# A change to a kernel

A Trainium2 kernel in raw Bass. Each change is traced through the code before it is run; then its result is given, and at the end why.

## The inputs

From the reference program:

~~~python
D_MODEL = 1024
BATCH = 1
SEQ = 512
DEPTH = 1
CHUNK = 64
Q_BLOCK = 128
ROPE_THETA = 10000.0
NORM_EPS = 1e-6
DA_HEADS = 4
DA_QK_DIM = 64
DA_V_DIM = 2 * DA_QK_DIM
DA_WIDTH = DA_HEADS * DA_V_DIM
HG_HEADS = 4
HG_DIM = 128
HG_WIDTH = HG_HEADS * HG_DIM
RW_HEADS = 8
RW_DIM = 64
RW_WIDTH = RW_HEADS * RW_DIM
RW_DECAY_LORA = 64
RW_A_LORA = 64
RW_V_LORA = 32
RW_GATE_LORA = 128
RW_GN_EPS = 64e-5
RW_COLS = (RW_WIDTH, RW_WIDTH, RW_WIDTH, RW_DECAY_LORA, RW_A_LORA, RW_GATE_LORA)
RW_SHIFT_WIDTH = sum(RW_COLS)
RW_SPLIT_IDX = tuple(np.cumsum(RW_COLS)[:-1].tolist())
N_BRANCHES = 3
FFN_HIDDEN = -(-8 * D_MODEL // (3 * 256)) * 256
ADA_WIDTH = 6 * D_MODEL
COL_SIZES = (
    2 * DA_HEADS * DA_QK_DIM, 2 * DA_HEADS * DA_QK_DIM, DA_WIDTH,
    HG_WIDTH, HG_WIDTH, HG_WIDTH, HG_WIDTH,
    RW_SHIFT_WIDTH,
    N_BRANCHES * D_MODEL,
)
IN_COLS = sum(COL_SIZES)
SPLIT_IDX = tuple(np.cumsum(COL_SIZES)[:-1].tolist())
~~~

The reference program's inputs, by name, type and shape:

~~~text
x: float32 [1, 512, 1024]
c: float32 [1, 1024]
positions: int32 [1, 512]
ada_w: float32 [1, 1024, 6144]
ada_b: float32 [1, 6144]
norm_mix_w: float32 [1, 1024]
norm_ffn_w: float32 [1, 1024]
w_in: float32 [1, 1024, 8448]
da_lambda: float32 [1, 4, 64]
da_subln_w: float32 [1, 128]
hg_lb: float32 [1, 512]
hg_norm_w: float32 [1, 128]
rw_mu: float32 [1, 1792]
rw_w0: float32 [1, 512]
rw_w2: float32 [1, 64, 512]
rw_a0: float32 [1, 512]
rw_a2: float32 [1, 64, 512]
rw_g2: float32 [1, 128, 512]
rw_k_k: float32 [1, 512]
rw_k_a: float32 [1, 512]
rw_r_k: float32 [1, 8, 64]
rw_gn_w: float32 [1, 512]
rw_gn_b: float32 [1, 512]
rw_v0: float32 [0, 512]
rw_v1: float32 [0, 512, 32]
rw_v2: float32 [0, 32, 512]
w_branch_a: float32 [1, 512, 1024]
w_branch_b: float32 [1, 512, 1024]
w_branch_c: float32 [1, 512, 1024]
w_out: float32 [1, 1024, 1024]
ffn_w_in: float32 [1, 1024, 5632]
ffn_w_out: float32 [1, 2816, 1024]
final_norm_w: float32 [1024]
~~~

## The kernel

This version passes the check below. Parts that the changes do not touch are left out, as marked.

~~~python
from contextlib import ExitStack
import concourse.bass as bass
from concourse import mybir
F32 = mybir.dt.float32
F32R = mybir.dt.float32r
U8 = mybir.dt.uint8
I32 = mybir.dt.int32
ALU = mybir.AluOpType
ACT = mybir.ActivationFunctionType
AX_X = mybir.AxisListType.X
P = 128
D = 1024
T = 512
KC = D // P
TB = T // P
# ... lines 16 to 23 left out
LEVELS = 7
RW_LEVELS = 6
PAIRS = T // P
DA_Q, DA_K, DA_V, HG_F, HG_I, HG_Q, HG_G, RW_U, GATES = 0, 512, 1024, 1536, 2048, 2560, 3072, 3584, 5376
# ... lines 28 to 30 left out
C_ID, C_PERM, C_ONES, C_BLK, C_MASK, C_MA, C_MB, C_ID64 = 0, 128, 256, 384, 512, 768, 896, 1024
C_FREQ, C_EPS, C_GEPS, C_HPI, C_SEL, C_SELT = 1088, 1089, 1090, 1091, 1092, 1124
NCONST = C_SELT + 512
EARLY = [
    [("rw lora", 2), ("rw kk", 2), ("rw kn", 4)] + [(("rw sums", n), 4) for n in range(3)]
    + [("rw pro", 2)] + [(("rw lev", i), 1) for i in range(1, RW_LEVELS - 1)]
# ... lines 37 to 49 stand in the diff
        end = total + sum(n for _, n in places)
        for name, n in places:
            if name == place:
                return number, total, end
            total += n
    raise KeyError(place)
def panels_before(part):
    parts = early_parts()
    return parts[part][0] if part < len(parts) else N_EARLY // 2
ADA = (0, 4, 1, 5, 2, 6, 3, 7) + tuple(range(12, 20)) + tuple(range(8, 12)) + tuple(range(20, 24))
RAW = 3
RING = 2
BANKS = 8
def panel_stream(w_in, ada_w, wbr, w_out, f_in, f_out):
    def stationary(w, col, kc=KC):
        return w.rearrange("(k p) n -> p k n", p=P)[:, 0:kc, col:col + 256]
    def moving(w, half, col):
        return w.rearrange("(k p) n -> p k n", p=P)[:, 4 * half:4 * half + 4, col:col + 512]
    out = [("ada", stationary(ada_w, 256 * n)) for n in ADA[:8]]
    late = [("ada", stationary(ada_w, 256 * n)) for n in ADA[8:]]
    for n in range(7):
# ... lines 71 to 84 stand in the diff
        out.append(("w", stationary(f_in, 256 * j)))
        if late:
            out.append(late.pop(0))
        out.append(("w", stationary(f_in, FFN + 256 * j)))
    fo = f_out.rearrange("(k p) n -> p k n", p=P)
    out += [("w", fo[:, 2 * j:2 * j + 2, :]) for j in range(FFN // 256)]
    assert not late
    return out
class Banks:
    def __init__(self):
        self.of, self.count, self.next, self.used = {}, [0] * BANKS, 0, BANKS
    def rotate(self, n):
        self.used, self.next = n, 0
    def add(self, *name, bank=None):
        if bank is None:
            bank = self.next
            self.next = (bank + 1) % self.used
        self.of[name] = (bank, self.count[bank])
        self.count[bank] += 1
def bank_plan():
    b = Banks()
    b.add("vectors")
    for q in range(4):
        b.add("ada", q)
        b.add("ada", 4 + q)
        b.add("h", 0, 2 * q)
# ... lines 111 to 121 stand in the diff
    for n in range(7):
        b.add("rw", 2 * n)
        b.add("rw", 2 * n + 1)
        late_ada()
# ... lines 126 to 135 left out
    def inverse_start(n):
        b.add("rw v", n)
        for ab in range(2):
            for g in range(2):
                b.add("rw sc", n, ab, g)
# ... lines 141 to 145 left out
    def level(n, i):
        if i < RW_LEVELS - 1:
            b.add("rw p", n, i)
        b.add("rw pt", n, i)
# ... lines 150 to 153 left out
    for c in range(PAIRS):
        last = c == PAIRS - 1
        b.add("rw kb", c, 0)
        b.add("rw o", c, bank=4 + c % 2)
# ... lines 158 to 186 left out
    for tb in range(TB):
        b.add("hg v", tb, bank=4 + tb)
    early(1)
    b.rotate(6)
    for lev in range(LEVELS + 1):
        for c in range(TB):
            b.add("hg sc", lev, c)
    for c in range(TB):
        b.add("hg tok", c)
# ... lines 196 to 198 left out
    for h in range(4):
        b.add("hg ss", h)
    b.rotate(8)
# ... lines 202 to 222 stand in the diff
            for m in range(2):
                b.add("branch", j, g, m)
    for n in range(2):
        for tb in range(TB):
# ... lines 227 to 229 left out
    for j in range(FFN // 256):
        for which in range(2):
            for m in range(2):
                b.add("ffn", j, which, m)
            if which == 0:
                late_ada()
    for tb in range(TB):
        for n in range(2):
            b.add("down", tb, n)
    assert not late
    return b
# ... lines 241 to 249 stand in the diff
    for j in range(FFN // 256):
        ends += [("bank", ("ffn", j, which, 1)) for which in range(2)]
    ends += [("down k", 2 * j + 2) for j in range(FFN // 256)]
    return ends
def build(nc, x, ada_w, w_in, wba, wbb, wbc, w_out, f_in, f_out, w2, a2, g2,
          vecs, consts, levels, gate_b, final_w, lam, positions, out):
    panels = panel_stream(w_in, ada_w, (wba, wbb, wbc), w_out, f_in, f_out)
    plan = bank_plan()
    with ExitStack() as ctx:
# ... lines 259 to 265 left out
        cst = sb("cst", [P, NCONST])
        lev_mask = sb("lev_mask", [P, 2 * LEVELS + 1, P], U8)
# ... lines 268 to 274 left out
        gate_row = sb("gate_row", [P, 2, D])
        ada_acc = sb("ada_acc", [P, 2, 2, 256])
        stage = gate_row[:, 1, :].rearrange("p (s t) -> p s t", s=2)
        early_out = nc.dram_tensor("early_out", (N_EARLY, P, T), F32, kind="Internal").ap()
# ... lines 279 to 287 left out
        x_in = at("x_in", 0, [P, TB, D])
        x_norm = at("x_norm", 16, [P, TB, D])
        h_tmp = at("h_tmp", 32, [P, 2, T])
        lev_f32 = at("lev_f32", 40, [P, 2 * LEVELS + 1, P])
# ... lines 292 to 314 left out
        UV = [[at(f"UV{p}{ab}", 24 + 4 * p + 2 * ab, [P, T]) for ab in range(2)] for p in range(2)]
        SC = [[at(f"SC{p}{ab}", 40 + 8 * p + 4 * ab, [P, 8, P]) for ab in range(2)] for p in range(2)]
# ... lines 317 to 336 left out
        qk = at("qk", 48, [P, 2, 4, T])
        v_tok = at("v_tok", 64, [P, TB, T])
        cos_sin = gate_row[:, 0, :].rearrange("p (s t) -> p s t", s=2)
        rot = at("rot", 76, [P, 4, T])
# ... lines 341 to 348 left out
        sg = [at("sg0", 0, [P, 3, 2, T]), at("sg1", 48, [P, 3, 2, T])]
# ... lines 350 to 363 left out
        bank_full = [ctx.enter_context(nc.semaphore(f"bank{b}_full")) for b in range(BANKS)]
        bank_free = [ctx.enter_context(nc.semaphore(f"bank{b}_free")) for b in range(BANKS)]
# ... lines 366 to 377 left out
        s_da_lo = sem("da_lo")
# ... lines 379 to 449 left out
        s_gates_in = [sem("gates_in0"), sem("gates_in1")]
# ... lines 451 to 465 left out
        def full(*use):
            bank, k = plan.of[use]
            return bank_full[bank], k + 1
        def free_sem(*use):
            return bank_free[plan.of[use][0]]
        def freed(*use):
            bank, k = plan.of[use]
            return bank_free[bank], k + 1
        weights = [n for n, (kind, _) in enumerate(panels) if kind == "w"]
        ends = panel_ends()
        assert len(ends) == len(weights)
        def slot_released(eng, m):
# ... lines 478 to 480 left out
            else:
                eng.wait_ge({"panel used": s_panel_used, "down k": s_down_k}[kind], what)
# ... lines 483 to 490 left out
        def split_by(place):
            number, part, end_ = stretch(place)
# ... lines 493 to 510 left out
        HALF = (slice(0, 64), slice(64, 128))
# ... lines 512 to 520 left out
        def _(sp):
            sp.dma_start(vrow[:, :], vecs).then_inc(s_vectors_in, 16)
            sp.dma_start(cst[:, :], consts).then_inc(s_constants_in, 16)
            for n, (kind, src) in enumerate(panels):
# ... lines 525 to 530 left out
        def _(pool):
# ... lines 532 to 535 left out
            def gate_bias(g):
                pool.dma_start(gate_row[:, g, :], gate_b[3 * D * g + 2 * D:3 * D * g + 3 * D].rearrange(
                    "(a n) -> a n", a=1).to_broadcast([P, D])).then_inc(s_gate_bias_in, 16)
# ... lines 539 to 544 left out
            for rows in HALF:
                nc.gpsimd.tensor_copy(lev64[rows, :, :], lev_f32[rows, 0:2 * RW_LEVELS, rows]).then_inc(s_masks, 1)
# ... lines 547 to 552 left out
            def reload(dst, u, n, arrived):
                pool.wait_ge(*spilled(u + n - 2))
                pool.wait_ge(*spilled(u + n - 1))
                pool.dma_start(dst, early_out[u:u + n].rearrange("u p t -> p u t")).then_inc(arrived, 16)
            for c in range(PAIRS):
                if c >= 2:
                    pool.wait_ge(*full("rw o", c - 2))
                for ab in range(2):
                    nc.gpsimd.memset(UV[c % 2][ab][HALF[1 - ab], :], 0.0).then_inc(s_rw_zero, 1)
                    pool.wait_ge(s_rw_zero, up(s_rw_zero))
            pool.wait_ge(*full("rw o", PAIRS - 1))
            reload(Z[:, :, :], E_Z, 4, s_z_in)
            reload(Hg[:, :, :], E_HG, 4, s_hg_in)
            pool.wait_ge(*freed("rw bv", 3))
            reload(Hq[:, :, :], E_HQ, 4, s_hq_in)
            pool.wait_ge(s_hg_k_left, 1)
            pool.wait_ge(*full("hg o", TB - 1))
# ... lines 570 to 583 stand in the diff
            pool.wait_ge(s_x1_ready, 2 * TB)
            pool.dma_start(final_row[:, :], final_w.rearrange("(a n) -> a n", a=1).to_broadcast([P, D])
# ... lines 586 to 591 left out
        def _(act):
            do = nc.scalar.activation
            split_next = [0]
            def split_hi():
                m = split_next[0]
                split_next[0] += 1
                if m >= len(weights):
                    return
                src = loaded(act, weights[m])
                if m >= RING:
                    slot_released(act, m - RING)
                do(whi[:, m % RING, 0:src.shape[1]], src, ACT.Copy).then_inc(s_panel_hi, 1)
                act.wait_ge(s_panel_hi, up(s_panel_hi))
            evicted = [0]
            def early(place):
                for part in early_parts()[:stretch(place)[1]]:
                    u = evicted[0]
                    if part[1] != u or not part[5]:
                        continue
                    evicted[0] += 1
                    act.wait_ge(*full("early", u))
                    if u >= 2:
                        act.wait_ge(*spilled(u - 2))
                    do(stage[:, u % 2, :], bank_of("early", u)[:, :], ACT.Copy).then_inc(free_sem("early", u), 1)
                    act.wait_ge(*freed("early", u))
                    act.dma_start(early_out[u], stage[:, u % 2, :]).then_inc(s_spilled[u % 2], 16)
                while split_next[0] < split_by(place):
                    split_hi()
            def norm(k, src, dst):
                for tb in range(TB):
# ... lines 622 to 627 left out
                    do(col(RSTD + tb), col(SS + tb), ACT.Sqrt, scale=1.0 / D, bias=cst[:, C_EPS:C_EPS + 1])\
# ... lines 629 to 695 left out
            def take_values(n):
                act.wait_ge(*full("rw v", n))
                ps = bank_of("rw v", n)
                do(UV[n % 2][0][HALF[0], :], ps[HALF[0], :], ACT.Copy).then_inc(s_rw_values, 1)
                act.wait_ge(s_rw_values, up(s_rw_values))
                do(UV[n % 2][1][HALF[1], :], ps[HALF[1], :], ACT.Copy).then_inc(free_sem("rw v", n), 1)
# ... lines 702 to 724 left out
            def take_u(c, ab):
                new = HALF[1 - ab]
# ... lines 727 to 737 left out
            for i in range(1, RW_LEVELS):
                take_t(0, i)
                if i < RW_LEVELS - 1:
                    early(("rw lev", i))
# ... lines 742 to 783 left out
            for c in range(4):
                act.wait_ge(*full("rw var", c))
                ps = bank_of("rw var", c)
                do(epi[:, c, :], ps[:, :], ACT.Ln, scale=1.0 / 64, bias=cst[:, C_GEPS:C_GEPS + 1])\
                    .then_inc(free_sem("rw var", c), 1)
                act.wait_ge(*freed("rw var", c))
# ... lines 790 to 799 stand in the diff
            act.wait_ge(s_hg_neg_abs, 1)
            do(q_lev[:, :, :], Hk[:, :, :], ACT.Exp).then_inc(s_act_step, 1)
# ... lines 802 to 807 left out
            split_hi()
# ... lines 809 to 821 left out
            for i in range(LEVELS):
# ... lines 823 to 827 left out
                early(("hg sc", i + 1))
            act.wait_ge(s_hg_lev, LEVELS)
            do(Z[:, :, :], Hb[:, :, :], ACT.Exp).then_inc(s_hg_e_b, 1)
            act.wait_ge(s_hg_e_b, up(s_hg_e_b))
            early("hg past")
            early("hg left")
# ... lines 834 to 836 left out
            for c in range(TB):
                early(("hg tok", c))
                act.wait_ge(*full("hg tok", c))
                ps = bank_of("hg tok", c)
                do(k_tok[:, :], ps[:, :], ACT.Copy).then_inc(free_sem("hg tok", c), 1)
                act.wait_ge(*freed("hg tok", c))
# ... lines 843 to 849 left out
            early("hg ss")
            for h in range(4):
                act.wait_ge(*full("hg ss", h))
                ps = bank_of("hg ss", h)
# ... lines 854 to 868 stand in the diff
                do(v_tok[:, tb, :], ps[:, :], ACT.Copy).then_inc(free_sem("da v", tb), 1)
                act.wait_ge(*freed("da v", tb))
# ... lines 871 to 878 stand in the diff
                        if t_ >= 3:
                            act.wait_ge(*full("da pt", t_ - 3))
# ... lines 881 to 884 left out
                if 1 <= t_ <= 4 * TB:
                    n = ((t_ - 1) % TB + 1) * P
                    act.wait_ge(*full("da pt", t_ - 1))
# ... lines 888 to 893 stand in the diff
                    act.wait_ge(*full("da o", h))
                    ps = bank_of("da o", h)
# ... lines 896 to 899 left out
                elif h >= 0 and t_ % 4 == 2:
                    act.wait_ge(*full("da ss", h))
                    ps = bank_of("da ss", h)
                    do(att2[:, :], ps[:, :], ACT.Ln, scale=1.0 / P, bias=cst[:, C_EPS:C_EPS + 1])\
                        .then_inc(free_sem("da ss", h), 1)
                    act.wait_ge(*freed("da ss", h))
                    do(att2[:, :], att2[:, :], ACT.Exp, scale=-0.5).then_inc(s_da_rstd, 1)
                    act.wait_ge(s_da_rstd, up(s_da_rstd))
                h = t_ // 4 - 2
                if h >= 0 and t_ % 4 == 0:
# ... lines 910 to 915 stand in the diff
                split_hi()
                act.wait_ge(s_gates_in[j % 2], 16 * (j // 2 + 1))
                do(sg[j % 2][:, :, :, :], sg[j % 2][:, :, :, :], ACT.Sigmoid).then_inc(s_gated, 1)
# ... lines 919 to 923 left out
            for n in range(4):
                split_hi()
            norm(1, x1, x1_norm)
            for j in range(FFN // 256):
                for which in range(2):
                    split_hi()
# ... lines 930 to 937 left out
            for j in range(FFN // 256):
# ... lines 939 to 944 left out
                split_hi()
            for tb in range(TB):
# ... lines 947 to 949 left out
                do(col(RSTD + tb), col(SS + tb), ACT.Sqrt, scale=1.0 / D, bias=cst[:, C_EPS:C_EPS + 1])\
                    .then_inc(s_rms, 1)
                act.wait_ge(s_rms, up(s_rms))
            assert split_next[0] >= len(weights), (split_next, len(weights))
        @block.vector
        def _(dve):
            v = nc.vector
            stream_next, split_next, taken = [0], [0], [0]
# ... lines 958 to 965 left out
            def ada_sum(n, i):
                src = loaded(dve, i).rearrange("p (k n) -> p k n", k=KC)
                if ADA.index(n) >= 2:
                    dve.wait_ge(*full("ada", ADA[ADA.index(n) - 2]))
                for k in range(KC):
# ... lines 971 to 974 left out
                    elif k < KC - 1:
# ... lines 976 to 982 left out
            def ada_out(n):
                dve.wait_ge(*full("ada", n))
                ps = bank_of("ada", n)
                section = n // 4
                if section in (2, 5):
                    dve.wait_ge(s_gate_bias_in, 16 * (1 + section // 3))
                    row = gate_row[:, section // 3, (n % 4) * 256:(n % 4) * 256 + 256]
                    tt(row, ps[:, 0:256], row, ALU.add).then_inc(free_sem("ada", n), 1)
                    dve.wait_ge(*freed("ada", n))
                else:
                    tt(ada_cols[:, 2 * n:2 * n + 2], ps[:, 0:2], vc[:, V_ADAB + 2 * n:V_ADAB + 2 * n + 2], ALU.add)\
                        .then_inc(free_sem("ada", n), 1)
                    dve.wait_ge(*freed("ada", n))
            def take_panel():
                m = split_next[0]
                split_next[0] += 1
                if m >= len(weights):
                    return
                i = weights[m]
                src = loaded(dve, i)
                dve.wait_ge(s_panel_hi, m + 1)
                n = src.shape[1]
                tt(wlo[:, m % RING, 0:n], src, whi[:, m % RING, 0:n].bitcast(F32), ALU.subtract)\
                    .then_inc(s_panel_taken, 1)
                dve.wait_ge(s_panel_taken, up(s_panel_taken))
                if i + 1 < len(panels) and panels[i + 1][0] == "ada":
                    late_sum(i + 1)
            def late_sum(i):
                ada_sum(ADA[8 + taken[0]], i)
                taken[0] += 1
            def early(place):
                while split_next[0] < split_by(place):
                    take_panel()
# ... lines 1016 to 1077 left out
                        .then_inc(free_sem("rw", b), 1)
# ... lines 1079 to 1149 left out
            def angles(x_):
                dst = ang[:, x_, :]
                if x_:
# ... lines 1153 to 1155 left out
                    ts(ang[:, 2, :], ang[:, 2, :], cst[:, C_FREQ:C_FREQ + 1], ALU.mult).then_inc(s_dve_step, 1)
# ... lines 1157 to 1176 left out
            def begin_inverse(n):
# ... lines 1178 to 1181 left out
                for ab in range(2):
                    for g in range(2):
                        dve.wait_ge(*full("rw sc", n, ab, g))
                        ps = bank_of("rw sc", n, ab, g)
                        mask = cst[:, C_MASK + P * ab:C_MASK + P * ab + P]
                        tt(SC[n % 2][ab][:, 4 * g:4 * g + 4, :], four(ps[:, :]), bcast(mask.unsqueeze(1), P, 4, P), ALU.mult)\
                            .then_inc(free_sem("rw sc", n, ab, g), 1)
                        dve.wait_ge(*freed("rw sc", n, ab, g))
# ... lines 1190 to 1197 left out
            def level(n, i):
# ... lines 1199 to 1203 left out
                dve.wait_ge(*full("rw pt", n, i))
                v.copy_predicated(XT[n % 2][:, :, :], lmask(i, 1), by_chunk(bank_of("rw pt", n, i)[:, :]))\
                    .then_inc(free_sem("rw pt", n, i), 1)
                dve.wait_ge(*freed("rw pt", n, i))
# ... lines 1208 to 1217 left out
            for i in range(1, RW_LEVELS):
                level(0, i)
                if i < RW_LEVELS - 1:
                    early(("rw lev", i))
            for c in range(PAIRS - 1):
                if c == 0:
                    angles(1)
                elif c == 1:
# ... lines 1226 to 1270 left out
            for c in range(4):
                ts(o_rows(c), o_rows(c), vc[:, V_GNW + c:V_GNW + c + 1], ALU.mult, vc[:, V_GNB + c:V_GNB + c + 1], ALU.add)\
# ... lines 1273 to 1278 stand in the diff
                dve.wait_ge(*full("rw g", c))
                ps = bank_of("rw g", c)
                tt(by_chunk(epi2[:, c, :]), o_rows(c), by_chunk(ps[:, :]), ALU.mult).then_inc(free_sem("rw g", c), 1)
                dve.wait_ge(*freed("rw g", c))
# ... lines 1283 to 1289 stand in the diff
            stt(Hk[:, :, :], Z[:, :, :], -1.0, Z[:, :, :], ALU.mult, ALU.min).then_inc(s_hg_neg_abs, 1)
            dve.wait_ge(s_hg_neg_abs, up(s_hg_neg_abs))
# ... lines 1292 to 1296 left out
            take_panel()
# ... lines 1298 to 1320 left out
            def gather(lev, mask):
                for c in range(TB):
                    dve.wait_ge(*full("hg sc", lev, c))
                    ps = bank_of("hg sc", lev, c)
                    v.copy_predicated(ST[:, c, :, :], bcast(mask.unsqueeze(1), P, 4, P), four(ps[:, :]))\
                        .then_inc(free_sem("hg sc", lev, c), 1)
                    dve.wait_ge(*freed("hg sc", lev, c))
            for i in range(LEVELS):
# ... lines 1329 to 1332 left out
                if i == 0:
                    dve.wait_ge(s_hg_key, 1)
                    gather(0, lev_mask[:, 2 * LEVELS, :])
# ... lines 1336 to 1344 left out
                early(("hg sc", i + 1))
            gather(LEVELS, lev_mask[:, 2 * LEVELS - 1, :])
# ... lines 1347 to 1352 left out
            early("hg past")
            early("hg left")
# ... lines 1355 to 1358 left out
            for c in range(TB - 1):
                early(("hg tok", c))
# ... lines 1361 to 1371 left out
                    v.tensor_copy(Hs[:, 0, 0:2], Hs[:, 0, 0:2]).then_inc(free_sem("hg s", c), 1)
                    dve.wait_ge(*freed("hg s", c))
# ... lines 1374 to 1379 stand in the diff
                tt(q_lev[:, h, :], q_lev[:, h, :], Z[:, h, :], ALU.mult).then_inc(s_dve_step, 1)
                dve.wait_ge(s_dve_step, up(s_dve_step))
# ... lines 1382 to 1384 left out
            for h in range(4):
                dve.wait_ge(s_hg_hi, h + 1)
# ... lines 1387 to 1393 stand in the diff
                ps = bank_of("da rot", n)
                x_ = qk[:, n // 4, n % 4, :]
                tt(rot[:, n % 4, :], ps[:, :], cos_sin[:, 1, :], ALU.mult).then_inc(free_sem("da rot", n), 1)
                dve.wait_ge(*freed("da rot", n))
                tt(x_, x_, cos_sin[:, 0, :], ALU.mult).then_inc(s_dve_step, 1)
                dve.wait_ge(s_dve_step, up(s_dve_step))
                tt(x_, x_, rot[:, n % 4, :], ALU.add).then_inc(s_roped, 1)
                dve.wait_ge(s_roped, up(s_roped))
            ada_out(19)
            for t_ in range(4 * TB + 5):
                if t_ % 4 == 0 and 4 <= t_ <= 4 * TB:
                    ada_out(7 + t_ // 4)
                if 1 <= t_ <= 4 * TB:
                    n, r = ((t_ - 1) % TB + 1) * P, (t_ - 1) % 3
                    dve.wait_ge(*freed("da s", t_ - 1, 0))
                    dve.wait_ge(*freed("da s", t_ - 1, 1))
                    v.reciprocal(col(RS, 2), col(SUM + 2 * r, 2)).then_inc(s_dve_step, 1)
# ... lines 1411 to 1418 left out
                if t_ < 4 * TB:
                    n, nb = (t_ % TB + 1) * P, NB + 2 * (t_ % 3)
                    for m in range(2):
                        dve.wait_ge(*full("da s", t_, m))
                        v.reduce_max(col(MX + m), bank_of("da s", t_, m)[:, 0:n], AX_X).then_inc(s_dve_step, 1)
# ... lines 1424 to 1433 stand in the diff
                    stt(att[:, :], att[:, :], col(SUBW), att2[:, :], ALU.mult, ALU.mult).then_inc(s_da_out, 1)
                    dve.wait_ge(s_da_out, up(s_da_out))
                h = t_ // 4 - 2
                if h >= 0 and t_ % 4 == 0:
# ... lines 1438 to 1443 stand in the diff
                gates, other = sg[j % 2], br[j]
                dve.wait_ge(s_gated, j + 1)
                dve.wait_ge(s_branch_in[j], 16)
                tt(other[:, :, :], gates[:, 2, :, :], other[:, :, :], ALU.mult).then_inc(s_dve_step, 1)
                dve.wait_ge(s_dve_step, up(s_dve_step))
                for m in range(2):
                    dve.wait_ge(*full("branch", j, 0, m))
                    tt(mg[:, m, :], gates[:, 0, m, :], bank_of("branch", j, 0, m)[:, :], ALU.mult)\
# ... lines 1452 to 1455 left out
                for m in range(2):
                    dve.wait_ge(*full("branch", j, 1, m))
                    tt(gates[:, 1, m, :], gates[:, 1, m, :], bank_of("branch", j, 1, m)[:, :], ALU.mult)\
                        .then_inc(free_sem("branch", j, 1, m), 1)
                    dve.wait_ge(*freed("branch", j, 1, m))
                    tt(mg[:, m, :], mg[:, m, :], gates[:, 1, m, :], ALU.add).then_inc(s_mg_sum, 1)
# ... lines 1462 to 1467 left out
            for n in range(3):
                take_panel()
            dve.wait_ge(s_x_again, 16)
            for n in range(2):
                if n:
                    take_panel()
                for tb in range(TB):
                    dve.wait_ge(*full("out", n, tb))
                    ps = bank_of("out", n, tb)
                    cols_ = slice(n * T, n * T + T)
# ... lines 1478 to 1487 left out
            for j in range(FFN // 256):
                take_panel()
                take_panel()
# ... lines 1491 to 1499 left out
                if j < 4:
                    ada_out(20 + j)
            for j in range(FFN // 256):
# ... lines 1503 to 1508 left out
                take_panel()
            dve.wait_ge(s_final_weight_in, 16)
            for tb in range(TB):
                for n in range(2):
                    dve.wait_ge(*full("down", tb, n))
                    ps = bank_of("down", tb, n)
                    cols_ = slice(n * T, n * T + T)
# ... lines 1516 to 1524 left out
        def _(pe):
# ... lines 1526 to 1529 left out
            ada_at = [i for i, (kind, _) in enumerate(panels) if kind == "ada"]
            def begin(*use):
                bank, k = plan.of[use]
                assert k == started[bank], use
                started[bank] += 1
                if k:
                    pe.wait_ge(bank_free[bank], k)
                return psum[bank]
            def end(instruction, *use):
                instruction.then_inc(bank_full[plan.of[use][0]], 1)
            def mm(out_, lhsT, rhs, start=True, stop=True):
                return t.matmul(out_, lhsT, rhs, start=start, stop=stop, skip_group_check=True)
            def next_panel():
                m = m_next[0]
                m_next[0] += 1
                pe.wait_ge(s_panel_taken, weights[m] + 1)
                return m % RING
            def split3(ps, w, x_, first, last):
                mm(ps, w[0], x_[0], first, False)
                mm(ps, w[0], x_[1], False, False)
                return mm(ps, w[1], x_[0], False, last)
            def stationary_unit(slot, m, xs, kcs, *use, h_from=None):
                ps = begin(*use)
                for k in range(kcs):
                    if h_from is not None:
                        pe.wait_ge(s_h_lo, h_from + k + 1)
                    at_ = slice(256 * k + P * m, 256 * k + P * m + P)
# ... lines 1557 to 1563 stand in the diff
                    for tb, ps in enumerate(tiles):
                        for k in range(4):
                            kk, cols_ = 4 * half + k, slice(T * k, T * k + T)
                            toks = slice(tb * P, tb * P + P)
                            last = split3(ps[:, :], (xs[0][:, kk, toks], xs[1][:, kk, toks]),
# ... lines 1569 to 1574 stand in the diff
                            between()
            def ada(n):
                pe.wait_ge(s_panel_taken, ada_at[ADA.index(n)] + 1)
                ps = begin("ada", n)
                acc = ada_acc[:, ada_slot(n), :, :]
                if n // 4 in (2, 5):
                    for x_ in range(2):
                        last = mm(ps[:, 0:256], ones, acc[:, x_, :], x_ == 0, x_ == 1)
                else:
                    for m in range(2):
                        for x_ in range(2):
                            last = mm(ps[:, m:m + 1], acc[:, x_, P * m:P * m + P], ones[:, 0:1], x_ == 0, x_ == 1)
                end(last, "ada", n)
            def late_ada():
                ada(ADA[late_next[0]])
                late_next[0] += 1
            def transposes(k, src, kcs):
                pe.wait_ge(s_normed, TB * (k + 1))
                for kc in kcs:
                    ps = begin("h", k, kc)
# ... lines 1595 to 1598 left out
            def early(place):
                inputs = {"h": (hhi, hlo), "rw": (oc_hi, oc_lo)}
                number, at, _ = stretch(place)
                for part in range(at, at + dict(EARLY[number])[place]):
                    panel, u, k0, source, begins, ends_ = early_parts()[part]
                    if part == 0 or panels_before(part - 1) != panel:
                        early_slot[0] = next_panel()
                    if u == E_RW:
                        pe.wait_ge(s_rw_split, 1)
                    ps, slot = begin("early", u) if begins else bank_of("early", u), early_slot[0]
                    for k in range(k0, k0 + 4):
                        at_ = slice(256 * k + P * (u % 2), 256 * k + P * (u % 2) + P)
                        last = split3(ps[:, :], (whi[:, slot, at_], wlo[:, slot, at_]),
                                      (inputs[source][0][:, k, :], inputs[source][1][:, k, :]),
                                      begins and k == k0, ends_ and k == k0 + 3)
                    if ends_:
                        end(last, "early", u)
            h_in = (hhi, hlo)
            pe.wait_ge(s_vectors_in, 16)
            pe.wait_ge(s_constants_in, 16)
            ps = begin("vectors")
            end(t.transpose(ps[:, 0:NVEC], vrow[:, :], cst[0:NVEC, C_ID:C_ID + NVEC]), "vectors")
# ... lines 1621 to 1624 left out
            for n in range(7):
                slot = next_panel()
                for m in range(2):
                    stationary_unit(slot, m, h_in, KC, "rw", 2 * n + m, h_from=None if n or m else 0)
                late_ada()
# ... lines 1630 to 1632 left out
            for c in range(4):
                ps = begin("rw w", c)
                end(mm(ps[:, :], lora_w[0:64, 0, c * P:c * P + P], lora_in[0:64, :]), "rw w", c)
                ps = begin("rw a", c)
                end(mm(ps[:, :], lora_w[64:128, 0, c * P:c * P + P], lora_in[64:128, :]), "rw a", c)
# ... lines 1638 to 1689 left out
            def level_p(n, i):
                pe.wait_ge(*freed("rw t", n, i))
                if i > 1:
                    pe.wait_ge(*freed("rw pt", n, i - 1))
# ... lines 1694 to 1712 left out
            def read_state(c, ab):
                new, uv, sc = HALF[1 - ab], UV[c % 2][ab], SC[c % 2][ab]
                for g in range(2):
                    pe.wait_ge(*freed("rw sc", c, ab, g))
# ... lines 1717 to 1744 left out
            def new_values(c, ab):
                new = HALF[1 - ab]
                pe.wait_ge(*freed("rw pt", c, RW_LEVELS - 1))
# ... lines 1748 to 1816 left out
            for c in range(4):
                ps = begin("rw mean", c)
                end(mm(by_chunk(ps[:, :]), pair_ones, o_rows(c)), "rw mean", c)
            for c in range(4):
                ps = begin("rw bv", c)
                end(mm(ps[:, :], cst[0:8, C_SELT + P * c:C_SELT + P * c + P], bonus[:, :]), "rw bv", c)
            early("rw var")
            pe.wait_ge(s_rw_sq, 1)
            for c in range(4):
                ps = begin("rw var", c)
                end(mm(ps[:, :], pair_ones, epi[:, c, :]), "rw var", c)
            pe.wait_ge(s_rw_lora, 2)
            for c in range(4):
                ps = begin("rw g", c)
                end(mm(ps[:, :], lora_w[:, 1, c * P:c * P + P], gate_lo[:, :]), "rw g", c)
            early("rw g")
            early("rw past")
            moving_units(h_in, [("hg v", tb) for tb in range(TB)])
# ... lines 1835 to 1837 left out
            for lev in range(LEVELS + 1):
                if lev:
                    early(("hg sc", lev))
                    pe.wait_ge(s_hg_lev, lev)
                else:
                    pe.wait_ge(s_hq_in, 16)
                q, k_ = (q_lev, k_lev) if lev else (Hq, Hk)
                for c in range(TB):
                    ps = begin("hg sc", lev, c)
                    for h in range(4):
                        last = mm(ps[:, h * P:h * P + P], k_[:, h, c * P:c * P + P], q[:, h, c * P:c * P + P])
                    end(last, "hg sc", lev, c)
            early("hg past")
            early("hg left")
            pe.wait_ge(s_hg_k_left, 1)
            for c in range(TB):
                early(("hg tok", c))
                ps = begin("hg tok", c)
                for h in range(4):
                    last = t.transpose(ps[:, h * P:h * P + P], Hk[:, h, c * P:c * P + P], ident)
                end(last, "hg tok", c)
                if c:
                    pe.wait_ge(*freed("hg s", c - 1))
                ps = begin("hg o", c)
                for h in range(4):
                    o, v_ = ps[:, h * P:h * P + P], Hv[:, c, h * P:h * P + P]
                    last = mm(o, v_, ST[:, c, h, :], True, c == 0)
                    if c:
                        last = mm(o, Hs[:, h, :], Hq[:, h, c * P:c * P + P], False, True)
                end(last, "hg o", c)
                if c < TB - 1:
                    pe.wait_ge(*freed("hg tok", c))
                    ps = begin("hg s", c)
                    for h in range(4):
                        last = mm(ps[:, h * P:h * P + P], k_tok[:, h * P:h * P + P], Hv[:, c, h * P:h * P + P])
                    end(last, "hg s", c)
            early("hg ss")
            pe.wait_ge(s_hg_sq, 1)
            for h in range(4):
                ps = begin("hg ss", h)
                end(mm(ps[:, :], ones, k_lev[:, h, :]), "hg ss", h)
            def rotated(ns):
                for n in ns:
# ... lines 1881 to 1888 stand in the diff
                pe.wait_ge(*freed("da v", tb))
# ... lines 1890 to 1900 stand in the diff
            for t_ in range(4 * TB + 3):
                if t_ >= 6 and t_ % 4 == 2:
                    pe.wait_ge(s_da_sq, (t_ - 6) // 4 + 1)
                    ps = begin("da ss", (t_ - 6) // 4)
                    end(mm(ps[:, :], ones, att2[:, :]), "da ss", (t_ - 6) // 4)
                if t_ + 2 < 4 * TB:
# ... lines 1907 to 1912 stand in the diff
                    if i == 0:
                        po = begin("da o", h)
                    for j in range(i + 1):
                        last = mm(po[:, i * P:i * P + P], v_tok[:, j, h * P:h * P + P],
# ... lines 1917 to 1919 left out
                if t_ < 4 * TB:
                    pe.wait_ge(s_da_p, t_ + 1)
                    ps = begin("da pt", t_)
                    for j in range(t_ % TB + 1):
                        last = t.transpose(ps[:, j * P:j * P + P], prob[:, t_ % 3, 0, j * P:j * P + P], ident)
                    end(last, "da pt", t_)
            pe.wait_ge(s_da_lo, 4)
            for j in range(4):
                for g, source in enumerate(((oa_hi, oa_lo), (ob_hi, ob_lo))):
# ... lines 1929 to 1932 left out
            for n in range(2):
                moving_units((mg_hi, mg_lo), [("out", n, tb) for tb in range(TB)])
            transposes(1, x1_norm, range(KC))
            for j in range(FFN // 256):
                for which in range(2):
                    slot = next_panel()
                    for m in range(2):
                        stationary_unit(slot, m, h_in, KC, "ffn", j, which, m, h_from=None if j or which or m else KC)
                    if which == 0 and j < 4:
                        late_ada()
            tiles = [[begin("down", tb, n) for n in range(2)] for tb in range(TB)]
            def down(slot, kk, tb, n):
                toks, col0 = slice(tb * P, tb * P + P), D * (kk % 2) + T * n
# ... lines 1946 to 1962 left out
def constants():
# ... lines 1964 to 1990 left out
    lev = np.zeros((P, 2 * LEVELS + 1, P), np.float32)
# ... lines 1992 to 1998 left out
def kernel(**inputs):
# ... lines 2000 to 2017 left out
    aps = [nc.dram_tensor(f"in_{k}", v.shape, mybir.dt.from_np(v.dtype), kind="ExternalInput").ap()
           for k, v in arrays.items()]
    aps.append(nc.dram_tensor("out_x", (T, D), F32, kind="ExternalOutput").ap())
# ... lines 2021 to 2023 left out
~~~

## The check

Each version is built for the chip and then run in the instruction-level simulator with its race detector on. The run must end, and the outputs must be finite and agree with the reference within bounds. A version can fail by a data race, a semaphore race, a deadlock, NaN or inf, wrong values, a read of memory that it has not written, or a refusal by the build. The simulator fills memory that was never written with NaN and refuses most reads of bytes that still belong to an earlier tile.

## Change 1, to the kernel above

~~~diff
--- before.py
+++ after.py
@@ -37,13 +37,22 @@
     + [((what, c), 1) for c in range(PAIRS - 1) for what in ("rw lo", "rw mid", "rw hi")]
     + [(("rw fin", k), 1) for k in range(5)]
     + [("rw mean", 2), ("rw var", 2), ("rw g", 4), ("rw past", 4), ("rw end", 0)],
-    [(("hg z", 0), 6), (("hg z", 1), 6)] + [(("hg sc", lev), 3) for lev in range(1, LEVELS + 1)]
-    + [("hg past", 3), ("hg left", 2)] + [(("hg tok", c), 1) for c in range(TB)] + [("hg ss", 2), ("hg end", 0)],
+    [(("hg z", 0), 2), (("hg z", 1), 2)] + [(("hg sc", lev), 1) for lev in range(1, LEVELS + 1)]
+    + [("hg past", 2), ("hg left", 1)] + [(("hg tok", c), 1) for c in range(TB)] + [("hg ss", 2), ("hg end", 0)],
+    [(("da", t), 2 if t % 4 == 3 else 1) for t in range(4 * TB)] + [(("da", 4 * TB + 1), 2), (("da", 4 * TB + 2), 2)]
+    + [("da end", 0)],
 ]
-E_Z, E_HQ, E_HG, E_QK, E_GATES, E_RW, N_EARLY = 0, 4, 8, 12, 20, 44, 52
+E_Z, E_HQ, E_HG, E_QK, E_RW, N_EARLY = 0, 4, 8, 12, 32, 52
+def e_gates(j):
+    return 20 + 6 * j + (8 if j >= 2 else 0)
 def early_parts():
-    parts = [(u // 2, u, 4 * half, "h", half == 0, half == 1) for u in range(E_RW) for half in range(2)]
-    return parts + [(u // 2, u, 0, "rw", True, True) for u in range(E_RW, N_EARLY)]
+    parts = []
+    for u in range(N_EARLY):
+        if E_RW <= u < E_RW + 8:
+            parts.append((u // 2, u, 0, "rw", True, True))
+        else:
+            parts += [(u // 2, u, 4 * half, "h", half == 0, half == 1) for half in range(2)]
+    return parts
 def stretch(place):
     total = 0
     for number, places in enumerate(EARLY):
@@ -71,14 +80,18 @@
         out += [("w", stationary(w_in, RW_U + 256 * n)), late.pop(0)]
     early = [("w", stationary(w_in, base + 256 * n)) for base in (HG_F, HG_Q, HG_G) for n in range(2)]
     early += [("w", stationary(w_in, DA_Q + 256 * n)) for n in range(4)]
-    early += [("w", stationary(w_in, GATES + D * g + 256 * j)) for j in range(4) for g in range(3)]
-    early += [("w", stationary(wbr[2], 256 * j, 4)) for j in range(4)]
-    at_hg = panels_before(stretch("rw end")[1])
+    gates = [("w", stationary(w_in, GATES + D * g + 256 * j)) for j in range(4) for g in range(3)]
+    early += gates[:6] + [("w", stationary(wbr[2], 256 * j, 4)) for j in range(4)] + gates[6:]
+    at_hg, at_da = (panels_before(stretch(place)[1]) for place in ("rw end", "hg end"))
     out += early[:at_hg]
     out += [("w", moving(w_in, half, HG_I)) for half in range(2)]
-    out += early[at_hg:]
+    out += early[at_hg:at_da]
     out += [("w", moving(w_in, half, DA_V)) for half in range(2)]
-    out += [late.pop(0) for _ in range(5)]
+    out.append(late.pop(0))
+    for n, panel in enumerate(early[at_da:]):
+        out.append(panel)
+        if n < 4:
+            out.append(late.pop(0))
     out += [("w", stationary(w, 256 * j, 4)) for j in range(4) for w in wbr[:2]]
     out += [("w", moving(w_out, half, 512 * n)) for n in range(2) for half in range(2)]
     for j in range(FFN // 256):
@@ -111,11 +124,11 @@
         b.add("h", 0, 2 * q + 1)
     late = list(ADA[8:])
     parts = early_parts()
-    stretch_end = [0] + [stretch(place)[1] for place in ("rw end", "hg end")]
+    stretch_end = [0] + [stretch(place)[1] for place in ("rw end", "hg end", "da end")]
     def early(number):
         for part in parts[stretch_end[number]:stretch_end[number + 1]]:
             if part[4]:
-                b.add("early", part[1], bank=6 + part[1] % 2)
+                b.add("early", part[1], bank=7 if number == 2 else 6 + part[1] % 2)
     def late_ada(bank=None):
         if late:
             b.add("ada", late.pop(0), bank=bank)
@@ -202,21 +215,22 @@
     for tb in range(TB):
         b.add("da v", tb)
     for n in range(8):
-        b.add("da rot", n)
-    late_ada()
+        b.add("da rot", n, bank=4 + n % 4)
+    late_ada(bank=0)
+    early(2)
     b.rotate(4)
     for t in range(-2, 4 * TB + 3):
         if t >= 6 and t % 4 == 2:
-            b.add("da ss", (t - 6) // 4, bank=5)
+            b.add("da ss", (t - 6) // 4, bank=4)
         if t + 2 < 4 * TB:
             for m in range(2):
                 b.add("da s", t + 2, m)
         if t in range(3, 4 * TB, 4):
-            late_ada(bank=5)
+            late_ada(bank=4)
         if 0 <= t < 4 * TB:
             b.add("da pt", t, bank=4)
     for h in range(4):
-        b.add("da o", h, bank=6 + h % 2)
+        b.add("da o", h, bank=5 + h % 2)
     b.rotate(8)
     for j in range(4):
         for g in range(2):
@@ -241,9 +255,10 @@
 def panel_ends():
     ends = [("bank", ("rw", 2 * n + 1)) for n in range(7)]
     early = [("bank", ("early", 2 * q + 1)) for q in range(N_EARLY // 2)]
-    at_hg = panels_before(stretch("rw end")[1])
+    at_hg, at_da = (panels_before(stretch(place)[1]) for place in ("rw end", "hg end"))
     ends += early[:at_hg] + [("panel used", 1), ("bank", ("hg v", TB - 1))]
-    ends += early[at_hg:] + [("panel used", 2), ("bank", ("da v", TB - 1))]
+    ends += early[at_hg:at_da] + [("panel used", 2), ("bank", ("da v", TB - 1))]
+    ends += early[at_da:]
     ends += [("bank", ("branch", j, g, 1)) for j in range(4) for g in range(2)]
     for n in range(2):
         ends += [("panel used", 3 + n), ("bank", ("out", n, TB - 1))]
@@ -570,14 +585,14 @@
             reload(qk[:, :, :, :].rearrange("p a h t -> p (a h) t"), E_QK, 8, s_qk_in)
             pool.wait_ge(s_roped, 8)
             gate_bias(0)
-            pool.wait_ge(*full("early", N_EARLY - 1))
+            pool.wait_ge(*full("early", E_RW + 7))
             for j in range(4):
                 if j == 1:
-                    pool.wait_ge(s_da_lo, 4)
+                    pool.wait_ge(*full("da pt", 4 * TB - 1))
                 elif j >= 2:
                     pool.wait_ge(s_mg_sum, 2 * j - 2)
                 reload(br[j][:, :, :], E_RW + 2 * j, 2, s_branch_in[j])
-                reload(sg[j % 2][:, :, :, :].rearrange("p g m t -> p (g m) t"), E_GATES + 6 * j, 6, s_gates_in[j % 2])
+                reload(sg[j % 2][:, :, :, :].rearrange("p g m t -> p (g m) t"), e_gates(j), 6, s_gates_in[j % 2])
             gate_bias(1)
             pool.wait_ge(s_mg_sum, 8)
             pool.dma_start(x1[:, :, :], x.rearrange("(b p) d -> p b d", p=P)).then_inc(s_x_again, 16)
@@ -790,10 +805,10 @@
             do(epi[:, :, :], epi[:, :, :], ACT.Exp, scale=-0.5).then_inc(s_rw_rstd, 1)
             act.wait_ge(s_rw_rstd, up(s_rw_rstd))
             early("rw g")
+            early("rw past")
             act.wait_ge(*freed("rw g", 3))
             do(oc_hi[:, :, :], epi2[:, :, :], ACT.Copy).then_inc(s_rw_hi, 1)
             act.wait_ge(s_rw_hi, up(s_rw_hi))
-            early("rw past")
             early("rw end")
             act.wait_ge(s_rw_split, 1)
             split_hi()
@@ -854,15 +869,15 @@
                 do(Z[:, h, :], ps[:, :], ACT.Ln, scale=1.0 / P, bias=cst[:, C_EPS:C_EPS + 1])\
                     .then_inc(free_sem("hg ss", h), 1)
                 act.wait_ge(*freed("hg ss", h))
+            early("hg end")
             do(Z[:, :, :], Z[:, :, :], ACT.Exp, scale=-0.5).then_inc(s_hg_rstd, 1)
             act.wait_ge(s_hg_rstd, up(s_hg_rstd))
+            split_hi()
             act.wait_ge(s_hg_out, 4)
             for h in range(4):
                 do(ob_hi[:, h, :], q_lev[:, h, :], ACT.Copy).then_inc(s_hg_hi, 1)
                 act.wait_ge(s_hg_hi, up(s_hg_hi))
-            early("hg end")
             act.wait_ge(s_hg_split, 4)
-            split_hi()
             for tb in range(TB):
                 act.wait_ge(*full("da v", tb))
                 ps = bank_of("da v", tb)
@@ -871,8 +886,6 @@
             for t_ in range(4 * TB + 5):
                 n = (t_ % TB + 1) * P
                 h = t_ // 4 - 1
-                if t_ == 4 * TB:
-                    split_hi()
                 if t_ < 4 * TB:
                     for m in range(2):
                         act.wait_ge(s_max, 2 * t_ + m + 1)
@@ -888,6 +901,8 @@
                     ps = bank_of("da pt", t_ - 1)
                     do(probT[(t_ - 1) % 2][:, 0:n], ps[:, 0:n], ACT.Copy).then_inc(free_sem("da pt", t_ - 1), 1)
                     act.wait_ge(*freed("da pt", t_ - 1))
+                if ("da", t_) in dict(EARLY[2]):
+                    early(("da", t_))
                 if h >= 0 and t_ % 4 == 1:
                     if h:
                         act.wait_ge(s_da_lo, h)
@@ -910,6 +925,7 @@
                     act.wait_ge(s_da_out, h + 1)
                     do(oa_hi[:, h, :], att[:, :], ACT.Copy).then_inc(s_da_hi, 1)
                     act.wait_ge(s_da_hi, up(s_da_hi))
+            early("da end")
             act.wait_ge(s_da_lo, 4)
             for j in range(4):
                 split_hi()
@@ -1273,6 +1289,7 @@
                     .then_inc(s_dve_step, 1)
                 dve.wait_ge(s_dve_step, up(s_dve_step))
             early("rw g")
+            early("rw past")
             tt(O, O, chunks(epi2), ALU.add).then_inc(s_dve_step, 1)
             dve.wait_ge(s_dve_step, up(s_dve_step))
             for c in range(4):
@@ -1283,7 +1300,6 @@
             dve.wait_ge(s_rw_hi, 1)
             tt(oc_lo[:, :, :], epi2[:, :, :], oc_hi[:, :, :].bitcast(F32), ALU.subtract).then_inc(s_rw_split, 1)
             dve.wait_ge(s_rw_split, up(s_rw_split))
-            early("rw past")
             early("rw end")
             take_panel()
             dve.wait_ge(s_z_in, 16)
@@ -1374,6 +1390,7 @@
             early(("hg tok", TB - 1))
             early("hg ss")
             early("hg end")
+            take_panel()
             dve.wait_ge(s_hg_rstd, 1)
             dve.wait_ge(s_hg_silu, 1)
             for h in range(4):
@@ -1387,7 +1404,6 @@
                 tt(ob_lo[:, h, :], q_lev[:, h, :], ob_hi[:, h, :].bitcast(F32), ALU.subtract)\
                     .then_inc(s_hg_split, 1)
                 dve.wait_ge(s_hg_split, up(s_hg_split))
-            take_panel()
             dve.wait_ge(s_cos_sin, 1)
             for n in range(8):
                 dve.wait_ge(*full("da rot", n))
@@ -1424,10 +1440,8 @@
                         dve.wait_ge(s_dve_step, up(s_dve_step))
                         ts(col(nb + m), col(MX + m), -0.125, ALU.mult).then_inc(s_max, 1)
                         dve.wait_ge(s_max, up(s_max))
-                if t_ in range(2, 4 * TB, 4):
-                    late_sum(weights[split_next[0]] - 4 + t_ // 4)
-                elif t_ == 4 * TB - 1:
-                    take_panel()
+                if ("da", t_) in dict(EARLY[2]):
+                    early(("da", t_))
                 h = t_ // 4 - 1
                 if h >= 0 and t_ % 4 == 3:
                     dve.wait_ge(s_da_rstd, h + 1)
@@ -1438,6 +1452,7 @@
                     dve.wait_ge(s_da_hi, h + 1)
                     tt(oa_lo[:, h, :], att[:, :], oa_hi[:, h, :].bitcast(F32), ALU.subtract).then_inc(s_da_lo, 1)
                     dve.wait_ge(s_da_lo, up(s_da_lo))
+            early("da end")
             for j in range(4):
                 take_panel()
                 take_panel()
@@ -1557,7 +1572,7 @@
                     last = split3(ps[:, :], (whi[:, slot, at_], wlo[:, slot, at_]),
                                   (xs[0][:, k, :], xs[1][:, k, :]), k == 0, k == kcs - 1)
                 end(last, *use)
-            def moving_units(xs, uses, between=None):
+            def moving_units(xs, uses, between=None, past_block=None):
                 tiles = [begin(*u) for u in uses]
                 for half in range(2):
                     slot = next_panel()
@@ -1569,6 +1584,8 @@
                                           (whi[:, slot, cols_], wlo[:, slot, cols_]), kk == 0, kk == KC - 1)
                         if half:
                             end(last, *uses[tb])
+                            if past_block:
+                                past_block(tb)
                     if not half:
                         last.then_inc(s_panel_used, 1)
                         if between:
@@ -1881,8 +1898,8 @@
                     pe.wait_ge(s_qk_in, 16)
                     ps = begin("da rot", n)
                     end(mm(ps[:, :], cst[:, C_PERM:C_PERM + P], qk[:, n // 4, n % 4, :]), "da rot", n)
-            moving_units(h_in, [("da v", tb) for tb in range(TB)], between=lambda: rotated(range(4)))
-            rotated(range(4, 8))
+            moving_units(h_in, [("da v", tb) for tb in range(TB)], between=lambda: rotated(range(4)),
+                         past_block=lambda tb: rotated([4 + tb]))
             late_ada()
             pe.wait_ge(s_roped, 8)
             for tb in range(TB):
@@ -1890,11 +1907,11 @@
             def scores(t_):
                 h, i = divmod(t_, TB)
                 n = (i + 1) * P
-                for m in range(2):
-                    rows = slice(64 * m, 64 * m + 64)
-                    ps = begin("da s", t_, m)
-                    mm(ps[:, 0:n], qk[rows, 0, h, i * P:i * P + P], qk[rows, 1, h, 0:n], True, False)
-                    end(mm(ps[:, n - P:n], cst[rows, C_MA:C_MA + P], cst[rows, C_MB:C_MB + P], False, True),
+                ps = [begin("da s", t_, m) for m in range(2)]
+                for m, rows in enumerate(HALF):
+                    mm(ps[m][:, 0:n], qk[rows, 0, h, i * P:i * P + P], qk[rows, 1, h, 0:n], True, False)
+                for m, rows in enumerate(HALF):
+                    end(mm(ps[m][:, n - P:n], cst[rows, C_MA:C_MA + P], cst[rows, C_MB:C_MB + P], False, True),
                         "da s", t_, m)
             scores(0)
             scores(1)
@@ -1907,6 +1924,8 @@
                     scores(t_ + 2)
                 if t_ in range(3, 4 * TB, 4):
                     late_ada()
+                if ("da", t_) in dict(EARLY[2]):
+                    early(("da", t_))
                 if 1 <= t_ <= 4 * TB:
                     h, i = divmod(t_ - 1, TB)
                     pe.wait_ge(*freed("da pt", t_ - 1))
~~~

### Trace

1. The diff, hunk by hunk.
 - EARLY, `early_parts`: the "hg" places shrink, a third list of ("da", t) places is added, the rw units move to 32..39, and `e_gates(j)` is new.
 - `panel_stream`, `panel_ends`: the order of weight panels changes. One late ada panel follows da v, and four are interleaved with the last early panels.
 - `bank_plan`: "da rot" goes on banks 4..7, third-stretch "early" on bank 7 only, "da ss", ada and "da pt" on bank 4, "da o" on 5/6.
 - Pool: waits on `full("early", E_RW + 7)` and `full("da pt", 15)`; gates come from `e_gates(j)`.
 - ACT and DVE: "rw past" and "hg end" move, `early(("da", t_))` goes inside the attention loop, "da end" after it.
 - PE: `past_block` is added in `moving_units`, scores are interleaved, and `early(("da", t_))` sits before the "da o" work.

2. Do the part counts match? EARLY[0] is 8 + 12 + 2 + 4 + 9 + 5 + 12 = 52. EARLY[1] is 4 + 7 + 2 + 1 + 4 + 2 = 20, ending at 72. EARLY[2] is 16 + 4 + 2 + 2 = 24, ending at 96. `early_parts` gives 64 parts for u 0..31, 8 for u 32..39 and 24 for u 40..51, which is 96. The counts close.

3. Do panels and units agree? `at_hg` is 26 // 2 = 13 and `at_da` is parts[72], u 40, panel 20. Panels: 10 for hg and qk, 6 gates (u 20..31), 4 wbr[2] (u 32..39), 6 gates (u 40..51). `e_gates` gives 20, 26, 40, 46, the same units. `panel_ends` keeps the same split, 13 + 2 + 7 + 2 + 6, so the `len(ends) == len(weights)` assert gains no mismatch here.

4. Ada order: after seven late ones come 19, then 8, 9, 10, 11 behind early panels 20..23. PE runs `late_ada()` after da v (19) and at t 3, 7, 11, 15. DVE reads 19 before the loop and `ada_out(7 + t_ // 4)` at 4, 8, 12, 16. `take_panel` performs the sums because the following panel is "ada". The order agrees.

5. Does "da rot" collide with open da v groups? Da v holds banks 0..3. Rot 0..3 use 4..7, and rot 4 + tb reuses them after DVE frees the earlier ones. DVE takes the second da v panel before the ob work, so it reaches those reads without needing rot 4. Ada 19 follows on bank 0, which `begin` guards. This closes.

6. Scores: both banks are begun first, then two matmuls are issued into each, with start and stop per group. The banks differ, so neither start clears the other's bits; the Trainium skill's PSUM page states that a clearing matmul covers its own 2 KiB bank. The operands are unchanged.

7. Pool at j = 1 now waits for "da pt" 15 full. `sg[1]` at 48..60 KiB lies on `qk` at 48..64 KiB, last read by scores(15), issued at t 13. The Trainium skill's TensorE page says matmuls complete in program order, so those reads are done. The place of `br[1]` is in lines left out, so whether it touches `v_tok` or `probT` is not shown.

8. "rw past" moved on ACT and DVE: ACT evicts units that end in "rw g", which PE runs after its rw g matmuls. Those need banks freed by earlier work, and not the O addition on DVE. No cycle appears in the printed lines.

9. The third stretch, by hand. Places from part 72: t 0 → 72, t 1 → 73, t 2 → 74, t 3 → 75 and 76, t 4 → 77. Units: u 40 is parts 72 and 73, u 41 is 74 and 75, u 42 begins at 76. All are on bank 7, by `bank=7 if number == 2`.

10. Can u 41 begin? At t 2 PE runs part 74, whose `begin("early", 41)` needs u 40 freed. ACT's `early(("da", 2))` walks `early_parts()[:stretch(place)[1]]` = parts[:74], which includes part 73, so it evicts u 40. Before that, ACT at t 2 waits for "da pt" 1, which PE issued at t 1. This trip closes.

11. Can u 42 begin? At t 3 PE runs `early(("da", 3))` with two parts. Part 75 ends u 41. Part 76 then does `begin("early", 42)`, which waits on `bank_free[7]` for the release of u 41.

12. Who releases u 41? Only ACT's copy in `early`. At place ("da", 3) the slice is parts[:75], so part 75 is not in it. `stretch(place)[1]` is the start of the place, as PE's `range(at, at + ...)` confirms. Release must come from `early(("da", 4))`, slice parts[:77].

13. What stands before that call on ACT at t 4? The diff puts it after the block `if 1 <= t_ <= 4 * TB:` with `act.wait_ge(*full("da pt", t_ - 1))`, so ACT waits for "da pt" 3. PE issues "da pt" 3 at the end of its t 3 trip, in `if t_ < 4 * TB: pe.wait_ge(s_da_p, t_ + 1)`, after `early(("da", 3))`.

14. Does anything break the ring? PE waits in part 76 for ACT's release; ACT waits for a transpose that PE has not reached. Each use of bank 7 has one release, so the count cannot be met by another. DVE releases no early bank. In stretches 0 and 1 consecutive units alternate between banks 6 and 7, so the next unit need not wait for the last one's copy; here the second bank is gone. The ring closes on every schedule.

15. Other double places: t 7 has parts 80 and 81, both u 44, with u 43 ended at t 6, so it would pass. T 11 has 85 and 86, ending u 46 and beginning u 47, the same ring. T 15 has 90 and 91, both u 49. `split_by` is left out, but it decides only panel splits and cannot release bank 7.

16. Ranking: the PE–ACT cycle at t 3 is certain and comes before the j = 1 reload, whose `br[1]` question stays open and is never reached, since "da pt" 15 never fills. Forecast: the run stops with PE waiting on bank 7 and ACT waiting on "da pt" 3, a deadlock.

Verdict before the run: it deadlocks (chance of passing: 3 in 100).

### Result

The version deadlocked.

~~~text
DeadlockException: Deadlock detected!
simulate(): machine quiescent with 42 timeline(s) still parked — deadlock:
  core 0 I-1380: parked on SemWait { wait: SyncWait { sync_type: semaphore, id: 104, ant_name: Some("bank4_full"), wait_mode: sem_ge_imm, wait_value: Some(27), wait_reg: None }, receive_overhead_ns: 8 }
  core 0 I-247: parked on SemWait { wait: SyncWait { sync_type: semaphore, id: 173, ant_name: Some("panel_taken"), wait_mode: sem_ge_imm, wait_value: Some(52), wait_reg: None }, receive_overhead_ns: 0 }
  core 0 I-3523: parked on SemWait { wait: SyncWait { sync_type: semaphore, id: 172, ant_name: Some("panel_hi"), wait_mode: sem_ge_imm, wait_value: Some(34), wait_reg: None }, receive_overhead_ns: 7 }
  core 0 I-416: parked on SemWait { wait: SyncWait { sync_type: semaphore, id: 104, ant_name: Some("bank4_full"), wait_mode: sem_ge_imm, wait_value: Some(45), wait_reg: None }, receive_overhead_ns: 8 }
  core 0 I-8378: parked on SemWait { wait: SyncWait { sync_type: semaphore, id: 115, ant_name: Some("bank7_free"), wait_mode: sem_ge_imm, wait_value: Some(29), wait_reg: None }, receive_overhead_ns: 29 }
[cut]
~~~

## Trying a fix

Steps 11 to 15 found it: PE's `bank7_free` 29 is unit 42's begin, ACT's `bank4_full` 27 is "da pt" 3, and 45, 18 uses later, is Pool's "da pt" 15. The message is cut. Doubles at 3 and 11 straddle units; trips 4 and 12 hold whole units.

~~~diff
--- before.py
+++ after.py
@@ -40,5 +40,5 @@
     [(("hg z", 0), 2), (("hg z", 1), 2)] + [(("hg sc", lev), 1) for lev in range(1, LEVELS + 1)]
     + [("hg past", 2), ("hg left", 1)] + [(("hg tok", c), 1) for c in range(TB)] + [("hg ss", 2), ("hg end", 0)],
-    [(("da", t), 2 if t % 4 == 3 else 1) for t in range(4 * TB)] + [(("da", 4 * TB + 1), 2), (("da", 4 * TB + 2), 2)]
+    [(("da", t), 2 if t % 8 in (4, 7) else 1) for t in range(4 * TB)] + [(("da", 4 * TB + 1), 2), (("da", 4 * TB + 2), 2)]
     + [("da end", 0)],
 ]
~~~

Doubles at 4, 7, 12 and 15 start at parts 76, 80, 86 and 90, each holding one whole unit. Every unit now begins in a later place than its predecessor ends, so ACT's call at that place frees bank 7. The total stays 96. Panels 20 to 25 are still begun in order; `split_by` is left out but likely follows the place's start. The remaining risk is the earlier j = 1 reload, if `br[1]` overlaps live attention data. Chance of passing: 77 in 100.

The patched version passed the check.

The run confirms that part 76 at t 4 ends the ring, with the double place at t 11 mended by the same line; the version was not run on a chip. The patch cures the fault and gives up the second early part at t 3 and t 11, now at t 4 and t 12. Reading `bank7_free` 29 and `bank4_full` 45 and 27 as those exact uses leans on left-out lines of `bank_plan`. The passing run shows the j = 1 reload clean only in the simulator.

## Why change 1 failed

At these places of the attention loop, a unit on the one bank may begin only in a place later than the one that ends its predecessor. ACT's `early(place)` evicts only parts before that place's start, and its next call stands behind a wait for the "da pt" that PE issues after its own `early`. The rule comes from `bank=7 if number == 2`, `parts[:stretch(place)[1]]` and that wait together; if ACT's next call did not need later work of PE, PE would only wait. The passing kernel ran no early part in the attention loop and alternated banks 6 and 7.

The code makes the wait unsatisfiable, so a chip would hang too; the Trainium skill's hang page names such waits as a cause.

The trace in hindsight. Steps 9 to 14 decided it, and they hold. Step 1 is wrong in one detail that decides nothing: only ACT moves "hg end", while on DVE that line stays and a `take_panel()` moves up behind it.

The patched version keeps the moves of steps 5, 6 and 8 and passes, so they neither hang nor spoil the values in that run. Step 15's second ring at t 11 was never reached in the failing run. In the patched version part 85 stands alone at t 11, and parts 86 and 87 share t 12. Step 7 left `br[1]` open on left-out lines; the patched version keeps that wait, and the race detector reported nothing there.

To carry over. When accumulation units are interleaved into another engine loop on a single PSUM bank, check that no one place both ends a unit and begins the next, if the evicting engine copies only after a result issued later in that same trip.
